# A change to a kernel

A Trainium2 kernel in raw Bass. Each change is traced through the code before it is run; then its result is given, and at the end why.

## The inputs

From the reference program:

~~~python
D_MODEL = 1024
BATCH = 1
SEQ = 256
DEPTH = 2
HEAD_DIM = 64
CHUNK = 64
FOX_HEADS = 4
FOX_BLOCK = 128
GLA_HEADS = 4
GLA_LOWRANK = 16
GLA_TAU = 16.0
RET_HEADS = 4
ROPE_THETA = 10000.0
SSD_HEADS = 8
SSD_GROUPS = 2
SSD_STATE = 64
SSD_CONV = 4
SSD_INNER = SSD_HEADS * HEAD_DIM
SSD_CONV_CH = SSD_INNER + 2 * SSD_GROUPS * SSD_STATE
FOX_W = FOX_HEADS * HEAD_DIM
GLA_W = GLA_HEADS * HEAD_DIM
RET_W = RET_HEADS * HEAD_DIM
N_BRANCH = 4
FFN_HIDDEN = ((8 * D_MODEL + 3 * 256 - 1) // (3 * 256)) * 256
NORM_EPS = 1e-6
IN_SPLITS = (FOX_W, FOX_W, FOX_W, FOX_HEADS,
             GLA_W, GLA_W, GLA_W, GLA_LOWRANK, GLA_W,
             RET_W, RET_W, RET_W, RET_W,
             SSD_INNER, SSD_CONV_CH, SSD_HEADS,
             N_BRANCH * D_MODEL)
N_IN = sum(IN_SPLITS)
N_BRANCHES = 4
BRANCH_WIDTH = D_MODEL // N_BRANCHES
MOBA_HEADS = 4
MOBA_HEAD_DIM = BRANCH_WIDTH // MOBA_HEADS
MOBA_BLOCK = 256
MOBA_TOPK = 3
Q_BLOCK = 128
CONV_WIDTH = 3
DIFF_HEADS = 4
def setup_inputs(seed=0):
    out = dict(first_inputs(seed))
    for name, value in second_inputs(seed + 1).items():
        if name != "x":
            out[name + "_2"] = value
    return out
def setup_inputs(seed=0):
    import zlib
    import numpy as np
    out = dict(_drawn_inputs(seed))
    spreads = {}
    factors = {'fox_qn': 3.825,
     'fox_kn': 5.695,
     'gla_norm': 2.858,
     'ret_norm': 2.851,
     'ssd_conv_b': 3.059,
     'diff_lambda_2': 2.89,
     'ssd_norm': 2.985,
     'diff_subln_g_2': 3.668,
     'pool_scale_2': 2.999,
     'ffn_norm_g_2': 2.861}
    for name, (base, spread) in spreads.items():
        noise = np.random.default_rng([zlib.crc32(name.encode()), seed]).standard_normal(out[name].shape)
        drawn = base * np.exp(spread * noise) if base else spread * noise
        out[name] = jnp.asarray(drawn.astype(out[name].dtype))
    for name, factor in factors.items():
        out[name] = (out[name] * factor).astype(out[name].dtype)
    return out
~~~

## The kernel

This version passes the check below. Parts that the changes do not touch are left out, as marked.

~~~python
import math
from contextlib import ExitStack
import numpy as np
import concourse.bass as bass
from concourse import mybir
F32 = mybir.dt.float32
# ... lines 7 to 12 stand in the diff
P = 128
D = 1024
S = 256
KT = D // P
NT = S // P
# ... lines 18 to 25 left out
FB = 256
RAW = 6
# ... lines 28 to 37 left out
def constants():
    a = np.arange(P)
    j, t = a[:, None], a[None, :]
    parts = [
# ... lines 42 to 45 left out
        ("clamp", np.concatenate([(j <= t) * BIG, np.full((P, P), BIG), (j <= t) * BIG], 1)),
# ... lines 47 to 55 left out
    at = 0
# ... lines 57 to 61 left out
    return np.eye(P, dtype=np.float32)
# ... lines 63 to 99 left out
    at, out = 0, []
# ... lines 101 to 123 left out
def block_chunks(wa, wb, wd):
    J = wa.shape[1] // FB
# ... lines 126 to 177 left out
def program(nc, a, out, stop=99):
    ctx = ExitStack()
    with ctx:
# ... lines 181 to 186 left out
        def sb(name, shape, dtype=F32, at=None):
            size = int(np.prod(shape[1:])) * 4
            if at is None:
                at = top[0]
                top[0] += size + (-size) % 32
                assert top[0] <= base + room, (name, top[0] - base, room)
            return nc.alloc_sbuf_tensor_at(name, shape, dtype, offset=at)
        ring_at = top[0]
        raw = sb("raw", [P, RAW, 2048])
        lo = sb("w_lo", [P, RAW, 2048], F32R, at=ring_at)
# ... lines 197 to 200 left out
        u_at = top[0]
# ... lines 202 to 204 left out
        ghi = sb("ghi", [P, 2, NT, P], F32R, at=u_at)
        glo = sb("glo", [P, 2, NT, P], F32R, at=u_at + 2048)
        ghi2 = sb("ghi2", [P, 2, NT, P], F32R, at=u_at + 16384)
# ... lines 208 to 213 stand in the diff
        y = sb("y", [P, D], at=u_at + 11264)
        y_hi = sb("y_hi", [P, D], F32R, at=u_at + 11264)
        y_lo = sb("y_lo", [P, D], F32R, at=u_at + 28672)
# ... lines 217 to 335 left out
        bank = [ctx.enter_context(nc.psum_tensor(f"bank{i}", [P, 512], F32)) for i in range(8)]
# ... lines 337 to 341 left out
        def sem(name):
            return ctx.enter_context(nc.semaphore(name))
        full = [sem(f"bank_full{i}") for i in range(8)]
        free = [sem(f"bank_free{i}") for i in range(8)]
        raw_full = [sem(f"raw_full{i}") for i in range(RAW)]
        hi_ready = sem("hi_ready")
        lo_ready = sem("lo_ready")
        w_used = sem("w_used")
        half_done = sem("half_done")
        up_done = sem("branch_half_done")
        x_loaded, cst_loaded, par_loaded = sem("x_loaded"), sem("cst_loaded"), sem("par_loaded")
        narrow_rounded, narrow_split, glab_loaded = sem("narrow_rounded"), sem("narrow_split"), sem("glab_loaded")
        ident_loaded, bias_loaded = sem("ident_loaded"), sem("bias_loaded")
        par2_loaded, rows_out, bias_in, fgain_in, stored = (sem(n) for n in
            ("par2_loaded", "bias_rows_out", "bias_in", "final_gain_in", "stored"))
        narrow_loaded, tiles_set = sem("narrow_loaded"), sem("constant_tiles_set")
        tri_ready = sem("triangles_ready")
        strips_zeroed = sem("strips_zeroed")
        angles_ready, rot_ready, rates_ready = sem("angles_ready"), sem("rotary_ready"), sem("rates_ready")
        lam_summed, lam_exp = sem("lambda_sums"), sem("lambda_exp")
        first_in = [sem(f"first_weights_in{i}") for i in range(3)]
# ... lines 363 to 368 stand in the diff
        rows_gained = sem("rows_gained")
        pick_ready = sem("pick_ready")
        gather_hi = sem("gather_hi")
        normal_out, slots_zeroed, places_ready, slots_filled = (sem(n) for n in
            ("normal_rows_out", "slots_zeroed", "places_ready", "slots_filled"))
        pulsed = sem("pool_pulsed")
        rows_normal, root_ready = sem("rows_normal"), sem("final_root_ready")
        y_rounded, squared, base_ready, gained, inverse_ready, scaled = (sem(n) for n in
            ("last_rows_rounded", "final_squares", "final_base_ready", "final_columns_gained", "final_inverse_ready", "final_columns_scaled"))
        slot_in, xg_in, y_out, rows_back, x_summed = (sem(n) for n in
            ("slot_in", "gathered_rows_in", "expert_rows_out", "expert_rows_back", "x_summed"))
        moe_gain_in = sem("moe_gain_in")
        dve_link, act_link, pool_link = sem("vector_link"), sem("scalar_link"), sem("pool_link")
# ... lines 382 to 385 left out
                     moba_exp=4, moba_p=4, conv_in=1, dif_exp=8, dif_p=4, kq2_hi=4, y_split=1, d_ss=1, d_rstd=1, y_dif=1, y_conv=1,
                     y_hi_b=4, merged_b=8, whole_b=4, m_hi_b=4)
        T = {name: sem(name) for name in STEPS}
# ... lines 389 to 395 stand in the diff
        def up_banks(k, n, br):
            if k[0] == "mix1":
                return ((0, 1), (2, 3), (X[0], X[1]), (X[2], X[3]))[br]
# ... lines 399 to 408 left out
        def claim(key, *banks, streamed=False):
            for b in banks:
                uses[b] += 1
                USE[key, b] = uses[b]
                if not streamed:
                    fulls[b] += 1
                    FULL[key, b] = fulls[b]
# ... lines 416 to 425 left out
        for k in phases:
            XREADY.append(last_x)
            if k[0] == "norm":
                for i in range(4):
                    claim(k, X[i])
                continue
            CH[k] = c
            if k[0] in ("mix1", "mix2"):
# ... lines 434 to 446 left out
                if k[0] == "mix1":
                    for i in range(1, ny):
                        claim((k, "yT", i), X[i % 4])
                    for n in range(2):
                        for br in range(4):
                            claim((k, "up", n, br), *up_banks(k, n, br), streamed=True)
# ... lines 453 to 455 left out
                for i in range(4):
                    claim((k, "mT", i), mbank(k, i))
                claim((k, "out"), 0, 1, 2, 3, streamed=True)
                HALF[k, "out"] = len(HALF) + 1
                c += 2 * nb + ny + 4
                last_x = [(b, USE[(k, "out"), b] + 1) for b in range(4)]
            else:
                J = FFJ[k[0]]
                FFB[k] = ffb
                if k[0] == "moe":
                    claim((k, "logits"), X[0])
                    claim((k, "router"), X[0])
                    claim((k, "rank"), X[1])
                    claim((k, "gather"), 2, 3)
                    u0, f0 = list(uses), list(fulls)
                    for j in range(J):
                        claim((k, "U", j), j % 2, streamed=True)
                        if j == J - 1:
                            claim((k, "next"), 2, 3)
                        claim((k, "T", j), j % 2)
                    claim((k, "D"), X[0], X[1], streamed=True)
                    JU, JF = [m - n for m, n in zip(uses, u0)], [m - n for m, n in zip(fulls, f0)]
                    HALF[k, "last"] = len(HALF) + 1
                    claim((k, "turned"), X[2])
                    for b in (2, 3):
                        uses[b], fulls[b] = uses[b] - 1, fulls[b] - 1
                    claim((k, "scatter"), X[3], 2, 3, X[2])
                    c += 2
                else:
# ... lines 485 to 491 stand in the diff
                    ffb += 2 * J
                    last_x = [(b, USE[(k, "D"), b] + 1) for b in X]
        END = c
        READY = dict(zip(phases, XREADY))
# ... lines 496 to 501 stand in the diff
            return USE[key, b] + 1
        def fl(key, b):
            return FULL[key, b]
# ... lines 505 to 510 left out
        def branch_sem(k, j):
            return (w_used, CH[k] + 32 + j // 4 + 1) if j % 4 == 3 else (up_done, UPS[k, j])
# ... lines 513 to 516 left out
        def walk(eng, J, u0, tr, u1, dn, middle=None, late=lambda: None):
            u0(0, 0, 0)
            u1(0, 0, 1)
            u0(1, 0, 2)
            tr(0, 0)
            u1(1, 0, 3)
            dn(0, 0, 4)
            n = (J - 3) // 2
            def blocks(first, end):
                with eng.Fori(first, end) as it:
                    for j in (1, 2):
                        u0(j + 1, it, 2 + 3 * j)
                        tr(j, it)
                        u1(j + 1, it, 3 + 3 * j)
                        dn(j, it, 4 + 3 * j)
            if middle is None:
                blocks(0, n)
            else:
                blocks(0, n // 2)
                middle()
                blocks(n // 2, n)
            for j in range(1 + 2 * n, J - 1):
                u0(j + 1, 0, 2 + 3 * j)
                tr(j, 0)
                u1(j + 1, 0, 3 + 3 * j)
                dn(j, 0, 4 + 3 * j)
            late()
            tr(J - 1, 0)
            dn(J - 1, 0, 3 * J - 1)
        def job_walk(eng, J, first, last, u0, tr, u1, dn, behind, late, after=lambda j: None):
# ... lines 547 to 584 left out
        def _(sp):
            def fetch_first():
                for i in range(4):
                    w = slice(512 * i, 512 * i + 512)
                    sp.dma_start(raw[:, 0, w], a["wdense"][0][:, w]).then_inc(first_in[i] if i < 3 else raw_full[0], 16)
                sp.dma_start(wsm[:, :, :, :].rearrange("p l k n -> p (l k n)"), a["narrow"]).then_inc(narrow_loaded, 16)
                sp.dma_start(gw2[0:16, :, :], a["gla_w2"].rearrange("l r n -> r l n")).then_inc(narrow_loaded, 16)
            def fetch(c, src, e=0, per=0):
# ... lines 593 to 598 stand in the diff
                if c == 2:
                    sp.dma_start(cst[:, :], a["cst"]).then_inc(cst_loaded, 16)
                if c == 0:
# ... lines 602 to 607 stand in the diff
            def job(e, expert, before):
                for o in range(per):
                    fetch(c0 - 1 + o, chunk(before, per - 1) if o == 1 else chunk(expert, max(o - 1, 0)), e, per)
            for n in range(per - 1):
                fetch(c0 + n, a["wexpert"][0, n])
            sp.wait_ge(routed, 1)
            nj = sp.value_load(jobs_i[0:1, MORE + 1:MORE + 2], min_val=NE, max_val=NE + MORE)
            with sp.Fori(1, NE) as e:
                job(e, e, e - 1)
            with sp.If(nj > NE):
                with sp.Fori(NE, nj) as e:
                    before, expert = (sp.value_load(jobs_i[0:1, bass.ds(e - NE + i, 1)], min_val=0, max_val=NE - 1) for i in range(2))
                    job(e, expert, before)
            before = sp.value_load(jobs_i[0:1, bass.ds(nj - NE, 1)], min_val=0, max_val=NE - 1)
            fetch(c0 - 1, chunk(before, per - 1), nj, per)
            for t in range(NT):
                for n in (1, 0):
                    if n == 1:
                        sp.wait_ge(norm_h, t + 1)
                    else:
                        sp.wait_ge(scaled, t + 1)
                    sp.dma_start(out[t * P:t * P + P, n * 512:n * 512 + 512], hrow[:, t, n * 512:n * 512 + 512]).then_inc(stored, 16)
            sp.wait_ge(stored, 16 * 2 * NT)
        @block.tensor
        def _(pe):
            mm = nc.tensor.matmul
            ident = ident_t[:, :]
            def tr(dst, src):
                return nc.tensor.transpose(dst, src, ident)
            def gemm_half(banks, c, k0, start, stop, it=0, middle=lambda: None):
                s, h = c % RAW, c % HI
# ... lines 639 to 688 left out
            def transposes_to(key, b, srcs):
                pe.wait_ge(free[b], use(key, b))
                for i, src in enumerate(srcs):
                    last = tr(bank[b][:, i * P:(i + 1) * P], src)
                last.then_inc(full[b], 1)
# ... lines 694 to 702 left out
            def next_norm(k):
                if k in NEXT and NEXT[k][2] != "moe":
                    norm(NEXT[k], (0, 1))
# ... lines 706 to 710 left out
            def values_across(key, b, pblk, v0, pairs=2):
# ... lines 712 to 715 left out
                last.then_inc(full[b], 1)
            def scores(hs, cols, lhs, rhs, start, done):
                for n, (a, b) in enumerate(((0, 0), (1, 0), (0, 1))):
                    for h in hs:
                        last = mm(bank[X[h]][:, cols], lhs(h, a), rhs(h, b), start=start and n == 0, stop=n == 2 and (start or done))
                        if n == 2 and done:
                            last.then_inc(full[X[h]], 1)
# ... lines 723 to 892 left out
            def attend2(k, pos):
# ... lines 894 to 958 left out
                elif pos in (16, 21):
                    b, key = X[2], (k, f"dy{0 if pos == 16 else 1}")
                    pe.wait_ge(free[b], use(key, b))
                    for t in range(NT):
                        last = tr(bank[b][:, t * S:t * S + P], oT2[:, t * P:t * P + P])
                    last.then_inc(full[b], 1)
            def mixer(k):
# ... lines 966 to 971 left out
                def branch_pair(br):
# ... lines 973 to 979 left out
                    for n in range(2):
                        banks = up_banks(k, n, br)
                        for b in banks:
                            pe.wait_ge(free[b], use((k, "up", n, br), b))
# ... lines 984 to 996 left out
                def branches():
                    c = c0 + 2 * nb
                    for j in range(4 * ny):
# ... lines 1000 to 1004 left out
                        if starts:
                            for b in banks:
                                pe.wait_ge(free[b], use((k, "up", n, br), b))
# ... lines 1008 to 1022 left out
                for pos in range(2 * nb):
                    n, half = divmod(pos, 2)
                    banks = [gbank(n, t, k) for t in range(NT)]
                    if half == 0:
                        for b in banks:
                            pe.wait_ge(free[b], use((k, "gemm", n), b))
                    gemm_half(banks, c0 + pos_step(k, pos), 4 * half, half == 0, half == 1,
                              middle=(lambda: rest_of_norm(k)) if pos == 0 else (lambda: merged_columns(0)) if not first and pos == 25 else lambda: None)
# ... lines 1031 to 1035 left out
                    if pos == 1 and k == phases[1]:
                        b = X[3]
                        pe.wait_ge(bias_loaded, 16 * 3)
                        pe.wait_ge(free[b], use("bias_rows", b))
                        mm(bank[b][0:8, 0:384], tab[0:33, :], onehot[0:33, :], start=True, stop=True).then_inc(full[b], 1)
# ... lines 1041 to 1056 left out
                for b in range(4) if first else range(2):
                    pe.wait_ge(free[b], use((k, "out"), b))
                def other_columns():
                    for b in (2, 3):
                        pe.wait_ge(free[b], use((k, "out"), b))
                for i in range(4):
                    pe.wait_ge(free[mbank(k, i)], ev((k, "mT", i), mbank(k, i)))
                    gemm_rows((0, 1, 2, 3), c, lambda kk, t: (mhi[:, 2 * i + kk, t * P:t * P + P], mlo[:, 2 * i + kk, t * P:t * P + P]),
                              i == 0, i == 3, by_half=i == 3, by_columns=i == 0 and not first,
                              middle=(lambda: next_norm(k)) if i == 3 else (lambda: merged_columns(1)) if i == 1
                              else other_columns if i == 0 and not first else lambda: None)
                    c += 1
            def feed_forward(k, J):
                c0 = CH[k]
                def up(j, it, c, half):
                    if j == 0:
                        for i in (2, 3) if half else (0,):
                            pe.wait_ge(free[X[i]], ev(("norm", k[1], k[0]), X[i]))
# ... lines 1075 to 1103 stand in the diff
            def gather(k):
                pe.wait_ge(rows_gained, NT)
                pe.wait_ge(pick_ready, 1)
                for i in range(2):
                    b = 2 + i
                    pe.wait_ge(free[b], use((k, "gather"), b))
# ... lines 1110 to 1113 left out
                    last.then_inc(full[b], 1)
            def scatter(k, J, nj):
                last = nj - 1
                def turned():
                    b = X[2]
                    pe.wait_ge(pick_ready, 2)
                    pe.wait_ge(free[b], use((k, "turned"), b))
                    for t in range(NT):
                        done = tr(bank[b][:, t * P:t * P + P], pick_g[:, t, :])
                    done.then_inc(full[b], 1)
                def spread(n):
# ... lines 1125 to 1127 left out
                    for b, t, half in SCATTER:
                        if half == n:
                            pe.wait_ge(free[b], use((k, "scatter"), b) + JU[b] * last)
                            mm(bank[b][:, :], pick_t[:, t, :], y_hi[:, n * 512:n * 512 + 512], start=True, stop=False)
                            mm(bank[b][:, :], pick_t[:, t, :], y_lo[:, n * 512:n * 512 + 512], start=False, stop=True).then_inc(full[b], 1)
# ... lines 1133 to 1155 left out
            def expert_job(k, J, e, first, last):
                c0, per = CH[k] - 1, 3 * J
                def up(j, it, c, half):
                    b = j % 2
                    if half == 0:
                        pe.wait_ge(free[b], use((k, "U", j), b) + 2 * it + JU[b] * e)
                    if j == 0:
                        pe.wait_ge(free[2 + half], ev((k, "gather"), 2 + half) + JU[2 + half] * e)
                    s, h = (c0 + c) % RAW, (c0 + c) % HI
                    pe.wait_ge(lo_ready, c0 + c + 1 + 6 * it + per * e)
                    for m in range(4):
                        kt, w = 4 * half + m, slice(m * 512, m * 512 + 512)
                        mm(bank[b][:, :], xhi[:, kt, 0:P], hi[:, h, w], start=kt == 0, stop=False)
                        mm(bank[b][:, :], xlo[:, kt, 0:P], hi[:, h, w], start=False, stop=False)
                        last = mm(bank[b][:, :], xhi[:, kt, 0:P], lo[:, s, w], start=False, stop=kt == KT - 1)
                    last.then_inc(w_used, 1)
                def next_rows():
                    pe.wait_ge(xg_in, 16 * e + 16)
                    for i in range(2):
                        b = 2 + i
                        pe.wait_ge(free[b], use((k, "next"), b) + JU[b] * e)
                        for m in range(4):
                            last = tr(bank[b][:, m * P:m * P + P], xg[:, (4 * i + m) * P:(4 * i + m + 1) * P])
                        last.then_inc(full[b], 1)
                def turn(j, it):
                    b = j % 2
                    if last and j == J - 1:
                        return
                    turn_block(j, it)
                def turn_block(j, it):
                    b = j % 2
                    pe.wait_ge(free[b], use((k, "T", j), b) + 2 * it + JU[b] * e)
                    tr(bank[b][:, 0:P], gprod[:, 0, 0:P])
                    tr(bank[b][:, P:2 * P], gprod[:, 0, P:2 * P]).then_inc(full[b], 1)
                def down(j, it, c):
                    if j == 0:
                        for b in (X[0], X[1]):
                            pe.wait_ge(free[b], use((k, "D"), b) + JU[b] * e)
# ... lines 1194 to 1198 left out
            for k, ready in zip(phases, XREADY):
# ... lines 1200 to 1206 left out
                else:
# ... lines 1208 to 1216 left out
                    last.then_inc(full[b], 1)
# ... lines 1218 to 1236 left out
        def _(act):
# ... lines 1238 to 1242 left out
            def go(dst, src, f, **kw):
                return nc.scalar.activation(dst, src, f, **kw)
# ... lines 1245 to 1350 left out
            def work1(k, pos):
# ... lines 1352 to 1422 left out
                elif pos == 20:
# ... lines 1424 to 1426 left out
                    go(kq[:, 0], E[:, 4:6, :], ACT.Copy).then_inc(T["kq_hi"], 1)
# ... lines 1428 to 1444 left out
            def work2(k, pos):
# ... lines 1446 to 1448 left out
                if pos in (2, 10):
                    key = (k, "aqk" if pos == 2 else "dqk")
                    for i, scale in ((0, 1.0), (2, 0.125 if pos == 2 else 32 ** -0.5)):
                        b = X[1 if i == 0 else 0]
                        wait_full(key, b)
                        go(kq2[:, i].rearrange("p a b -> p (a b)"), bank[b][:, :], ACT.Copy, scale=scale).then_inc(T["kq2_hi"], 1)
# ... lines 1455 to 1479 left out
            def round_y(k, i):
# ... lines 1481 to 1487 left out
                for j in range(2):
                    kt = 2 * i + j
                    src = ybT[:, j, :] if straight else bank[b][:, j * 256:j * 256 + 256]
# ... lines 1491 to 1532 left out
            def feed_forward(k, J):
                c0 = CH[k]
                def up_done(j, it, c):
                    conv(c0 + c + 2, it)
                    for t in range(NT):
                        act.wait_ge(w_used, c0 + c + 1 + 6 * it)
# ... lines 1539 to 1547 stand in the diff
                    b = 2 + i
                    act.wait_ge(full[b], fl((k, "gather"), b) + JF[b] * e)
                    go(xhi[:, 4 * i:4 * i + 4, 0:P], bank[b][:, :].rearrange("p (m n) -> p m n", m=4), ACT.Copy).then_inc(gather_hi, 1)
            def rows_done(k, J, o, e, by_half=False, halves=(0, 1)):
                for n in halves:
                    if by_half and n == 0:
                        act.wait_ge(half_done, HALF[k, "last"])
                    else:
                        act.wait_ge(w_used, CH[k] - 1 + o + 1 + 3 * J * e)
                    if by_half:
                        go(y_hi[:, n * 512:n * 512 + 512], bank[X[n]][:, :], ACT.Copy).then_inc(y_rounded, 1)
                    else:
                        go(y[:, n * 512:n * 512 + 512], bank[X[n]][:, :], ACT.Copy).then_inc(free[X[n]], 1)
            def expert_job(k, J, e, first, last):
                c0, per = CH[k] - 1, 3 * J
                def down(j, it, c):
                    if not (last and j == J - 2):
                        conv(c0 + c + 2, it, e, per)
                def up_done(j, it, c):
# ... lines 1567 to 1570 left out
                    go(silu[:, 0, :], bank[j % 2][:, 0:FB], ACT.Silu).then_inc(silu_done, 1)
                def turn(j, it):
                    b = j % 2
                    act.wait_ge(full[b], fl((k, "T", j), b) + it + JF[b] * e)
                    go(ghi[:, :, j % 2, :], bank[b][:, 0:FB].rearrange("p (a b) -> p a b", a=2), ACT.Copy).then_inc(ghi_done, 1)
                    if j == 0 and not first:
                        rows_done(k, J, 1, e, halves=(1,))
                job_walk(act, J, first, last, lambda j, it, c: conv(c0 + c + 2, it, e, per), turn, up_done, down, lambda: None, lambda: gathered(k, e + 1))
# ... lines 1579 to 1592 left out
            for k, ready in zip(phases, XREADY):
# ... lines 1594 to 1600 left out
                else:
                    def normalised(t):
                        act.wait_ge(rows_gained, t + 1)
                        go(hnorm[:, t, :], hrow[:, t, :], ACT.Copy, scale=nstat[:, 4 + t:5 + t]).then_inc(rows_normal, 1)
# ... lines 1605 to 1623 left out
                    for t in range(NT):
                        act.wait_ge(gained, t + 1)
                        act.wait_ge(inverse_ready, t + 1)
                        go(hrow[:, t, 0:512], hrow[:, t, 0:512], ACT.Copy, scale=inverse2[:, t:t + 1]).then_inc(scaled, 1)
# ... lines 1628 to 1630 left out
        def _(dve):
# ... lines 1632 to 1637 left out
            def conv(c, it=0, eo=0, per=0):
# ... lines 1639 to 1641 left out
                V.tensor_tensor(lo[:, c % RAW, :], raw[:, c % RAW, :], hi[:, c % HI, :].bitcast(F32),
                                ALU.subtract).then_inc(lo_ready, 1)
            def conv_first(i):
# ... lines 1645 to 1649 left out
                V.tensor_tensor(lo[:, 0, w], raw[:, 0, w], hi[:, 0, w].bitcast(F32), ALU.subtract).then_inc(first_lo if i < 3 else lo_ready, 1)
            def lo_tiles(b, hi_sem, hi_val, i, gain, row=lambda kt, part: (xhi, xlo)[part][:, kt, :]):
                dve.wait_ge(hi_sem, hi_val)
                for j in range(2):
                    kt = 2 * i + j
                    src = bank[b][:, j * 256:j * 256 + 256]
# ... lines 1656 to 1761 left out
            def convolve(k, i):
# ... lines 1763 to 1765 left out
                src = [bank[b][:, j * 256:j * 256 + 256] for j in range(2)]
# ... lines 1767 to 1785 left out
            def split_kq(k, key, n, i, b, scale=None):
                dve.wait_ge(T["kq_hi"], at("kq_hi", k[1], n))
                h, src = kq[:, i].rearrange("p a b -> p (a b)").bitcast(F32), bank[b][:, :]
# ... lines 1789 to 2031 left out
            def mixer(k):
# ... lines 2033 to 2044 left out
                def last_sums(n):
                    dve.wait_ge(T[added], at(added, l, 4 * n + 4 if first else 2 * n + 6))
                    for t in range(NT):
                        b = up_banks(k, n, 3)[t]
                        dve.wait_ge(free[b], ev((k, "up", n, 3), b))
                        m = u[:, t, n * 512:n * 512 + 512]
                        V.tensor_tensor(m, m, gates[:, t, 3072 + n * 512:3072 + n * 512 + 512], ALU.add).then_inc(T[name], 1)
                def split_merged(half):
                    for i in (2 * half, 2 * half + 1):
                        b, done = mbank(k, i), "m_hi" if first else "m_hi_b"
                        dve.wait_ge(T[done], at(done, l, i + 1))
                        V.scalar_tensor_tensor(out=mlo[:, 2 * i:2 * i + 2, :], in0=bank[b][:, :].rearrange("p (j t) -> p j t", j=2), scalar=0.5,
                                               in1=mhi[:, 2 * i:2 * i + 2, :].bitcast(F32), op0=ALU.mult, op1=ALU.subtract).then_inc(free[b], 1)
# ... lines 2058 to 2113 left out
            def feed_forward(k, J):
                c0, f0 = CH[k], FFB[k]
                def down(j, it, c):
                    if j < J - 1:
                        conv(c0 + c + 2, it)
                def up_done(j, it, c):
                    conv(c0 + c + 2, it)
# ... lines 2121 to 2126 stand in the diff
                    for t in range(NT):
# ... lines 2128 to 2135 stand in the diff
                    last = V.tensor_scalar(pick[:, t, :], C("slots"), jobpos[:, t, 0:1], nstat[:, 4 + t:5 + t], ALU.is_equal, ALU.mult)
                last.then_inc(pick_ready, 1)
            def pick_last(k, e):
# ... lines 2139 to 2145 left out
            def gathered(k, e, halves=(0, 1)):
                for i in halves:
                    b, rows = 2 + i, slice(4 * i, 4 * i + 4)
                    dve.wait_ge(gather_hi, 2 * e + i + 1)
                    V.tensor_tensor(xlo[:, rows, 0:P], bank[b][:, :].rearrange("p (m n) -> p m n", m=4),
                                    xhi[:, rows, 0:P].bitcast(F32), ALU.subtract).then_inc(free[b], 1)
            def scattered(k, e):
                dve.wait_ge(x_summed, 4 * NT)
                for n in range(2):
                    half = slice(n * 512, n * 512 + 512)
                    dve.wait_ge(y_rounded, n + 1)
                    V.tensor_tensor(y_lo[:, half], bank[X[n]][:, :], y_hi[:, half].bitcast(F32), ALU.subtract).then_inc(free[X[n]], 1)
# ... lines 2158 to 2160 left out
                for b, t, n in BY_ROWS:
                    half = slice(n * 512, n * 512 + 512)
                    dve.wait_ge(full[b], fl((k, "scatter"), b) + JF[b] * e)
# ... lines 2164 to 2174 left out
            def expert_job(k, J, e, first, last):
                c0, per, f0 = CH[k] - 1, 3 * J, FFB[k]
                def down(j, it, c):
# ... lines 2178 to 2187 left out
                def up_done(j, it, c):
# ... lines 2189 to 2196 left out
                    V.tensor_tensor(gprod[:, 0, :], bank[j % 2][:, FB:2 * FB], silu[:, 0, :], ALU.mult).then_inc(free[j % 2], 1)
                    if last and j == J - 1:
                        V.tensor_tensor(*halves[1], ALU.subtract).then_inc(lo_ready, 1)
                def turn(j, it):
                    dve.wait_ge(ghi_done, f0 + j + 1 + 2 * it + J * e)
                    V.tensor_tensor(glo[:, :, j % 2, :], bank[j % 2][:, 0:FB].rearrange("p (a b) -> p a b", a=2),
                                    ghi[:, :, j % 2, :].bitcast(F32), ALU.subtract).then_inc(free[j % 2], 1)
# ... lines 2204 to 2361 left out
        def _(pool):
            G = nc.gpsimd
# ... lines 2364 to 2368 left out
            def load(dst, src):
                pool.dma_start(dst, src).then_inc(par2_loaded, 16)
# ... lines 2371 to 2375 left out
            def mix1(k):
                l, c0 = k[1], CH[k]
                G.memset(zs[:, :, :, :].bitcast(F32), 0.0).then_inc(strips_zeroed, 1)
                if l == 0:
# ... lines 2380 to 2385 left out
                    G.tensor_copy(strip_one[:, 0:3], C("strip")).then_inc(tri_ready, 1)
                for n in (3, 4):
                    for t in range(NT):
                        pool.wait_ge(free[gbank(n, t)], ev((k, "gemm", n), gbank(n, t)))
                if l == 0:
                    pool.wait_ge(rot_ready, 1)
                for t in range(NT):
# ... lines 2393 to 2396 left out
                    G.tensor_tensor(t0, x1, cs, ALU.mult)
                    G.tensor_tensor(t1, x2, sn, ALU.mult)
                    link(G.tensor_tensor(t2, x1, sn, ALU.mult))
                    link(G.tensor_tensor(x1, t0, t1, ALU.subtract))
                    link(G.tensor_tensor(t0, x2, cs, ALU.mult))
                    last = G.tensor_tensor(x2, t2, t0, ALU.add)
# ... lines 2403 to 2406 left out
                for r in range(2):
                    for t in range(NT):
                        xs = u[:, t, U1["xbc"] + 256 * r:U1["xbc"] + 256 * r + 256].rearrange("p (h d) -> p h d", d=HD)
                        last = G.tensor_tensor(dx[:, r, t, :].rearrange("p (h d) -> p h d", d=HD), xs,
                                               heads8[:, l, 8 + 4 * r:12 + 4 * r].unsqueeze(2).to_broadcast([P, 4, HD]), ALU.mult)
                    last.then_inc(T["ssd_dx"], 1)
            def merge(k):
                l, first = k[1], k[0] == "mix1"
                name = "merged" if first else "merged_b"
                for n, br in ((0, 1), (0, 2), (1, 1), (1, 2)) if first else ((0, 1), (1, 1), (0, 2), (1, 2)):
                    for t in range(NT):
                        b0, b = up_banks(k, n, 0)[t], up_banks(k, n, br)[t]
                        if br == 1:
                            pool.wait_ge(free[b0], ev((k, "up", n, 0), b0))
                        else:
                            pool.wait_ge(T[name], at(name, l, (4 if first else 2) * n + t + 1))
# ... lines 2423 to 2428 stand in the diff
                pool.dma_start(normal_rows.rearrange("(t p) d -> p t d", p=P), hnorm[:, :, :]).then_inc(normal_out, 16)
                pool.wait_ge(slots_zeroed, 16 + 16 * MORE)
                pool.wait_ge(places_ready, 1)
# ... lines 2432 to 2437 left out
                def fetch_rows(e):
                    pool.dma_start(slot_i[:, :], slot_rows[bass.ds(e * P, P), 0:1]).then_inc(slot_in, 16)
                    pool.wait_ge(slot_in, 16 * e)
                    G.tensor_tensor(pulse[:, 1:2], pulse[:, 0:1], pulse[:, 0:1], ALU.add).then_inc(pulsed, 1)
                    pool.indirect_dma_start(xg[:, :], None, normal_rows, bass.IndirectOffsetOnAxis(slot_i[:, 0:1], 0)).then_inc(xg_in, 16)
                def job(e, first, last):
# ... lines 2444 to 2449 left out
                    if last:
                        G.tensor_tensor(pulse[:, 1:2], pulse[:, 0:1], pulse[:, 0:1], ALU.add).then_inc(pulsed, 1)
                    else:
                        if not first:
                            for b in (2, 3):
                                pool.wait_ge(full[b], fl((k, "next"), b) + JF[b] * (e - 1))
# ... lines 2456 to 2464 left out
                for b, t, n in SCATTER[0:NT]:
                    pool.wait_ge(free[b], ev((k, "scatter"), b) + JU[b] * (nj - 1))
                    G.tensor_tensor(hrow[:, t, 0:512], x[:, t, 0:512], fgain[:, 0:512], ALU.mult).then_inc(gained, 1)
            for k, ready in zip(phases, XREADY):
# ... lines 2469 to 2476 left out
                elif k[0] == "norm" and k[2] == "moe":
# ... lines 2478 to 2480 left out
                    for t in range(NT):
                        G.tensor_tensor(hrow[:, t, :], x[:, t, :], mgain[:, :], ALU.mult).then_inc(rows_gained, 1)
                    G.memset(pulse[:, :], 0.0)
                    G.memset(back[0][:, 0, :], 0.0)
                    link(G.memset(zero_i[:, :], 0))
# ... lines 2486 to 2491 left out
                    for b, v in ready:
                        pool.wait_ge(free[b], v)
                    pool.dma_start(glab[:, :], a["gla_b"][k[1]].partition_broadcast(P)).then_inc(glab_loaded, 16)
# ... lines 2495 to 2500 stand in the diff
                        pool.wait_ge(full[X[2]], fl((k, "dy1"), X[2]))
                        pool.dma_start(mgain[:, :], a["ffn_norm_g_2"][k[1]].partition_broadcast(P)).then_inc(moe_gain_in, 16)
FFJ = {"ffn1": FH1 // FB, "ffn2": FH1 // FB, "moe": FH2 // FB}
# ... lines 2504 to 2536 left out
~~~

## The check

Each version is built for the chip and then run in the instruction-level simulator with its race detector on. The run must end, and the outputs must be finite and agree with the reference within bounds. A version can fail by a data race, a semaphore race, a deadlock, NaN or inf, wrong values, a read of memory that it has not written, or a refusal by the build. The simulator fills memory that was never written with NaN and refuses most reads of bytes that still belong to an earlier tile.

## Change 1, to the kernel above

~~~diff
--- before.py
+++ after.py
@@ -7,6 +7,7 @@
 F32R = mybir.dt.float32r
 I32 = mybir.dt.int32
 U32 = mybir.dt.uint32
+U16 = mybir.dt.uint16
 ALU = mybir.AluOpType
 ACT = mybir.ActivationFunctionType
 AX = mybir.AxisListType.X
@@ -208,6 +209,11 @@
         glo2 = sb("glo2", [P, 2, NT, P], F32R, at=u_at + 16384 + 2048)
         silu = sb("silu", [P, NT, FB], at=u_at + 4096)
         gprod = sb("gprod", [P, NT, FB], at=u_at + 6144)
+        gprod_h = sb("gprod_h", [P, NT, FB, 2], U16, at=u_at + 6144)
+        planes = sb("planes", [P, NT, 2 * FB], U16, at=u_at + 12288)
+        planes_t = sb("planes_t", [P, NT, 4, P], U16, at=u_at + 14336)
+        gturn = sb("gturn", [P, NT, 2, P], at=u_at + 28672)
+        gturn_h = sb("gturn_h", [P, NT, 2, P, 2], U16, at=u_at + 28672)
         pick = sb("pick", [P, NT, P], at=u_at + 8192)
         pick_g = sb("pick_g", [P, NT, P], at=u_at + 9216)
         pick_t = sb("pick_t", [P, NT, P], F32R, at=u_at + 10240)
@@ -363,6 +369,8 @@
         first_hi, first_lo = sem("first_weights_hi"), sem("first_weights_lo")
         norm_rstd, norm_h, norm_hi = sem("norm_rstd"), sem("norm_rows"), sem("norm_hi")
         silu_done, ghi_done = sem("silu_done"), sem("gated_hi")
+        planes_out, planes_in = sem("planes_out"), [sem(f"planes_in{t}") for t in range(NT)]
+        gturn_ready, glo_done = sem("gated_turned"), sem("gated_lo")
         route_m, route_e = sem("route_max"), sem("route_exp")
         chosen_ready, routed = sem("chosen_ready"), sem("routed")
         router_rounded, router_split = sem("router_rounded"), sem("router_split")
@@ -389,7 +397,7 @@
         def at(name, l, n=1):
             return l * STEPS[name] + n
         uses, fulls = [0] * 8, [0] * 8
-        USE, FULL, CH, FFB, HALF = {}, {}, {}, {}, {}
+        USE, FULL, CH, FFB, HALF, TURN = {}, {}, {}, {}, {}, {}
         UPS = {}
         def gbank(n, t, k=None):
             return 2 * ((n + (k is not None and k[0] == "mix2")) % 2) + t
@@ -485,7 +493,9 @@
                     for j in range(J):
                         for t in range(NT):
                             claim((k, "U", j), 2 * (j % 2) + t, streamed=True)
-                            claim((k, "T", j), 2 * (j % 2) + t)
+                            if j == J - 1:
+                                claim((k, "T", j), 2 * (j % 2) + t)
+                    TURN[k] = len(TURN) * NT * (J - 1)
                     claim((k, "D"), *X, streamed=True)
                     HALF[k, "D"] = len(HALF) + 1
                     c += 3 * J
@@ -496,6 +506,8 @@
         NEXT = dict(zip(phases, phases[1:]))
         def gated(j):
             return (ghi2, glo2) if j % 2 else (ghi, glo)
+        def turn_no(k, j, t, it=0):
+            return TURN[k] + NT * j + t + 1 + 2 * NT * it
         def use(key, b):
             return USE[key, b]
         def ev(key, b):
@@ -593,6 +605,7 @@
                 if c >= RAW:
                     sp.wait_ge(w_used, c - RAW + 1 + per * e)
                 sp.dma_start(raw[:, c % RAW, :], src).then_inc(raw_full[c % RAW], 16)
+            TURNS = {CH[k] + (1 if j == 0 else 3 * j): (k, j) for k in TURN for j in range(FFJ[k[0]] - 1)}
             for t in range(NT):
                 sp.dma_start(x[:, t, :], a["x"][0, t * P:t * P + P, :]).then_inc(x_loaded, 16)
             for c in range(END - 2):
@@ -602,6 +615,11 @@
                     fetch_first()
                 else:
                     fetch(c, a["wdense"][c])
+                    if c - RAW in TURNS:
+                        k, j = TURNS[c - RAW]
+                        for t in range(NT):
+                            sp.wait_ge(planes_out, turn_no(k, j, t))
+                            sp.dma_start_transpose(planes_t[:, t], planes[:, t, :]).then_inc(planes_in[t], 16)
             c0, per = END - 2, 3 * FFJ["moe"]
             def chunk(expert, n):
                 return a["wexpert"][bass.ds(expert, 1), n].rearrange("a p n -> (a p) n")
@@ -1075,29 +1093,30 @@
                     banks = [gbank(j, t) for t in range(NT)]
                     if half == 0:
                         for b in banks:
-                            pe.wait_ge(free[b], use((k, "U", j), b) + 2 * it)
+                            pe.wait_ge(free[b], use((k, "U", j), b) + it)
                     gemm_half(banks, c0 + c, 4 * half, half == 0, half == 1, it,
                               middle=(lambda: rest_of_norm(k)) if j == 0 and half == 0 else lambda: None)
-                def turn(j, it):
-                    if j < J - 1:
-                        turn_block(j, it)
-                def turn_block(j, it):
+                def turn_last():
+                    j = J - 1
                     for t in range(NT):
                         b = gbank(j, t)
-                        pe.wait_ge(free[b], use((k, "T", j), b) + 2 * it)
+                        pe.wait_ge(free[b], use((k, "T", j), b))
                         tr(bank[b][:, 0:P], gprod[:, t, 0:P])
                         tr(bank[b][:, P:2 * P], gprod[:, t, P:2 * P]).then_inc(full[b], 1)
                 def down(j, it, c):
                     if j == 0:
                         for b in X:
                             pe.wait_ge(free[b], use((k, "D"), b))
-                    for t in range(NT):
-                        b = gbank(j, t)
-                        pe.wait_ge(free[b], ev((k, "T", j), b) + 2 * it)
+                    if j < J - 1:
+                        pe.wait_ge(glo_done, turn_no(k, j, NT - 1, it))
+                    else:
+                        for t in range(NT):
+                            b = gbank(j, t)
+                            pe.wait_ge(free[b], ev((k, "T", j), b))
                     gh, gl = gated(j)
                     gemm_rows(X, c0 + c, lambda kk, t: (gh[:, kk, t, :], gl[:, kk, t, :]), j == 0, j == J - 1, it, by_half=j == J - 1,
-                              middle=lambda: turn_block(J - 1, 0) if j == J - 2 else next_norm(k) if j == J - 1 else None)
-                walk(pe, J, lambda j, it, c: up(j, it, c, 0), turn, lambda j, it, c: up(j, it, c, 1), down)
+                              middle=lambda: turn_last() if j == J - 2 else next_norm(k) if j == J - 1 else None)
+                walk(pe, J, lambda j, it, c: up(j, it, c, 0), lambda j, it: None, lambda j, it, c: up(j, it, c, 1), down)
             def finite_products(widths):
                 for n in widths:
                     mm(bank[X[3]][:, 0:n], C("ones"), cst[:, 0:n], start=True, stop=True)
@@ -1539,9 +1558,14 @@
                         go(silu[:, t, :], bank[gbank(j, t)][:, 0:FB], ACT.Silu, scale=nstat[:, 4 + t:5 + t]).then_inc(silu_done, 1)
                 def turn(j, it):
                     for t in range(NT):
-                        b = gbank(j, t)
-                        act.wait_ge(full[b], fl((k, "T", j), b) + it)
-                        go(gated(j)[0][:, :, t, :], bank[b][:, 0:FB].rearrange("p (a b) -> p a b", a=2), ACT.Copy).then_inc(ghi_done, 1)
+                        if j < J - 1:
+                            act.wait_ge(gturn_ready, turn_no(k, j, t, it))
+                            src = gturn[:, t]
+                        else:
+                            b = gbank(j, t)
+                            act.wait_ge(full[b], fl((k, "T", j), b))
+                            src = bank[b][:, 0:FB].rearrange("p (a b) -> p a b", a=2)
+                        go(gated(j)[0][:, :, t, :], src, ACT.Copy).then_inc(ghi_done, 1)
                 walk(act, J, lambda j, it, c: conv(c0 + c + 2, it) if c else None, turn, up_done, lambda j, it, c: conv(c0 + c + 2, it))
             def gathered(k, e):
                 for i in range(2):
@@ -2121,6 +2145,8 @@
                     for t in range(NT):
                         b = gbank(j, t)
                         dve.wait_ge(silu_done, f0 + 2 * j + t + 1 + 4 * it)
+                        if j > 0:
+                            dve.wait_ge(planes_out, turn_no(k, j - 1, t, it))
                         V.scalar_tensor_tensor(out=gprod[:, t, :], in0=bank[b][:, FB:2 * FB], scalar=nstat[:, 4 + t:5 + t],
                                                in1=silu[:, t, :], op0=ALU.mult, op1=ALU.mult).then_inc(free[b], 1)
                 def turn(j, it):
@@ -2128,8 +2154,11 @@
                         b = gbank(j, t)
                         dve.wait_ge(ghi_done, f0 + 2 * j + t + 1 + 4 * it)
                         gh, gl = gated(j)
-                        V.tensor_tensor(gl[:, :, t, :], bank[b][:, 0:FB].rearrange("p (a b) -> p a b", a=2),
-                                        gh[:, :, t, :].bitcast(F32), ALU.subtract).then_inc(free[b], 1)
+                        if j < J - 1:
+                            V.tensor_tensor(gl[:, :, t, :], gturn[:, t], gh[:, :, t, :].bitcast(F32), ALU.subtract).then_inc(glo_done, 1)
+                        else:
+                            V.tensor_tensor(gl[:, :, t, :], bank[b][:, 0:FB].rearrange("p (a b) -> p a b", a=2),
+                                            gh[:, :, t, :].bitcast(F32), ALU.subtract).then_inc(free[b], 1)
                 walk(dve, J, lambda j, it, c: conv(c0 + c + 2, it), turn, up_done, down)
             def pick_first():
                 for t in range(NT):
@@ -2423,6 +2452,18 @@
                         pool.wait_ge(free[b], ev((k, "up", n, br), b))
                         m = u[:, t, n * 512:n * 512 + 512]
                         G.tensor_tensor(m, m, gates[:, t, br * 1024 + n * 512:br * 1024 + n * 512 + 512], ALU.add).then_inc(T[name], 1)
+            def turn_blocks(k):
+                for j in range(FFJ[k[0]] - 1):
+                    for t in range(NT):
+                        b = gbank(j, t)
+                        pool.wait_ge(free[b], ev((k, "U", j), b))
+                        G.tensor_copy(planes[:, t, :].rearrange("p (h n) -> p h n", h=2),
+                                      gprod_h[:, t].rearrange("p n h -> p h n")).then_inc(planes_out, 1)
+                    for t in range(NT):
+                        pool.wait_ge(planes_in[t], 16 * (turn_no(k, j, t) - t - 1) // NT + 16)
+                        if TURN[k] + j > 0:
+                            pool.wait_ge(glo_done, turn_no(k, j, t) - NT)
+                        G.tensor_copy(gturn_h[:, t], planes_t[:, t].rearrange("p (h m) n -> p m n h", h=2)).then_inc(gturn_ready, 1)
             def expert_jobs(k):
                 pool.dma_start(fgain[:, :], a["final_norm_g_2"].partition_broadcast(P)).then_inc(fgain_in, 16)
                 pool.wait_ge(rows_normal, NT)
@@ -2495,6 +2536,8 @@
                 elif k[0] == "mix1":
                     mix1(k)
                     merge(k)
+                elif k in TURN:
+                    turn_blocks(k)
                 elif k[0] == "mix2":
                     merge(k)
                     if k[1] == L1 - 1 and ("moe", k[1]) in phases:
~~~

### Trace

1. Hunks in order.
- U16 dtype is added.
- `gprod_h` aliases `gprod`. `planes` is at u_at+12288, `planes_t` at +14336, and `gturn`/`gturn_h` at +28672.
- Semaphores `planes_out`, `planes_in[0..1]`, `gturn_ready` and `glo_done` are added.
- `TURN` is added, and "T" is claimed only for block J-1. `turn_no` counts blocks.
- SP issues two transposes per block after weight chunk c.
- PE: the U wait becomes `+ it`, transposes remain only for J-1, and `down` waits on `glo_done`.
- ACT and DVE `turn` read `gturn` for j<J-1. The DVE `gprod` write waits on `planes_out`.
- Pool gets `turn_blocks`, called for phases in TURN.

2. Sizes. `planes` is 2·512·2 = 2048 bytes, 12288..14336. `planes_t` is 2·4·128·2 = 2048, 14336..16384, and `ghi2` begins at 16384. `gturn` is 2·2·128·4 = 2048, 28672..30720, inside the range `y_lo` already names. `gprod` holds 6144..8192 and `pick` starts at 8192. `y` (11264..15360) and `y_lo` overlap the new names but belong to the expert phase, which is claimed after the dense ones. The new buffers take explicit offsets, so `top` does not grow.

3. Layout. `planes[p, h*256+n]` is half h of gprod column n. The transpose in blocks of 128 gives `planes_t[q, m4, p] = planes[p, 128*m4+q]`, with m4 = 2h+m. `"p (h m) n -> p m n h"` with h=2 puts both halves of column 128m+q, token p, next to each other. Viewed as fp32, `gturn[q, t, m, p]` equals what `tr` put at bank columns 128m+p. Do the halves survive the copy? Both sides are uint16, and values below 65536 are exact even through fp32. The `[P,2,P]` shape matches `gh[:, :, t, :]`.

4. Legality. Pool touches SBUF only. The transpose is issued from SP, has a 2-byte element, 128 partitions and an SBUF destination; the Trainium skill's DMA page asks for these. It lists bf16 and fp16 as examples of the 2-byte type; uint16 has the same width. Slot offsets are multiples of 1024 above a base that `sb` pads to 32. Could a second transposing stream corrupt it? The only transposes printed are on SP. Whether the builder takes the 3-D destination is not decided by a printed line, though the element counts agree (128·512).

5. Bank counts. J = FH1/FB is unseen; from FFN_HIDDEN = 2816 it would be 11. Blocks j and j+2 share a bank, and one iteration of `blocks` covers two blocks, so one use per bank per iteration: `use(U,j)+it` is right. DVE's `up_done` gives one `free` per U, and the early `turn` no longer gives one. Block J-1 keeps both claims, its PE `full` and its DVE `free`. No "T" wait for an earlier block remains on PE or ACT.

6. Numbers. First phase: TURN=0, j=0 gives turn_no 1 and 2. j=1, it=1 gives 0+2+t+1+4 = 7+t, which is block 3: correct. With J=11 the last turned block is 9 and gives 19, 20; the second phase starts from TURN=20. The `planes_in[t]` wait is `16*(TURN+2j)//2+16`: j=0 gives 16, j=9 gives 160, and the second phase's j=0 gives 176. Each t has its own semaphore, and block j+1's transpose is issued only after Pool has consumed block j, so two DMAs never share a count in flight. ffn1 and ffn2 have the same J in FFJ, so multiplying by `len(TURN)` is sound.

7. WAR on `gprod`. The old guard was PE order (tr(j) ahead of u1(j+1)). Now Pool is the reader, and DVE waits `planes_out >= turn_no(k, j-1, t, it)` before block j. For j=0 of a later phase, the last reader was PE's `turn_last`, ahead of later matmuls whose `w_used` ACT awaits before silu. Closed.

8. WAR on `planes`. Pool writes block j+1 only after waiting `planes_in` for both t of block j; full counts mean the DMA is finished with them. On `planes_t`: SP issues transpose(j+1,t) after `planes_out(j+1,t)`. That Pool instruction follows the gturn copies of block j, each Q7 core works in order, and completion needs all eight cores, so the older reads are over. Both Pool copies stay within their partitions, so no cross-core hazard arises.

9. WAR on `gturn`. Pool waits `glo_done >= turn_no - NT`, which is DVE's read of the same t in block j-1. DVE itself waited for `ghi_done`, ACT's read. At a phase start the value names the previous phase's block J-2. For the very first block the wait is skipped; nothing earlier used it.

10. WAR on `ghi/glo`: removing PE's tr(j) removed an ordering. Could ACT write gated(j) while PE still reads it for down(j-2)? ACT turn(j) comes after ACT up_done(j), which waits `w_used` for u1(j). PE order is ..., dn(j-2), u0(j+1-1), ..., where block j's second half is issued after dn(j-2).

11. Correcting the order in step 10: PE runs dn(j-2), u0(j), u1(j), dn(j-1). Matmuls complete in program order, so `w_used` at u1(j) covers dn(j-2). Likewise `silu`: ACT turn(j) waits both `gturn_ready`, which follows DVE's gprod(j), before up_done(j+1) rewrites silu.

12. PE `down(j)` waits for t=1 of `glo_done`; VectorE is strict FIFO, so t=0 is also done, and `ghi_done` is behind both.

13. Deadlock question: SP waits on planes_out(j) after fetch(p+6), where p is 1 for j=0 and 3j otherwise, relative to CH. fetch(p+6) needs chunk p used: PE u1(j), with no need of turn j. planes_out(j) needs gprod(j), whose DVE and ACT `up_done` first convert p+2, already fetched. Turn(j) on DVE/ACT is preceded by conversion of 4+3j = p+4 (j=0: chunk 4, below p+6 = 7). So nothing on the chain needs chunk p+7. The last transposes are tied to c = CH+3J, the first chunk of the next phase. The phase list is unseen, but a mixer with dense chunks must follow for that chunk to lie below END-2. Pool's gturn(j) wait on glo_done(j-1) precedes DVE's gprod(j) in DVE order; no cycle.

14. Reuse of the u region. Mixer data is last read by PE ahead of the FFN matmuls, and planes are written after those. The next mixer's writers follow PE gemms, which follow down(J-2) and hence `glo_done`; Pool reads and transposes are behind that. Aliases in lines 217 to 335 are left out and cannot be judged.

15. Pool phase order. `elif k in TURN` catches only dense FFN keys; "norm" and "moe" keys are absent from TURN. Later Pool work starts after block J-2, before PE's last down needs anything from it.

16. Weighing. Every count, slot guard and dependency chain examined closes. The riskiest new access is SP's transpose into `planes_t` over Pool's previous reads, closed by `sp.wait_ge(planes_out, turn_no(k, j, t))`. Remaining doubt lies in unseen aliases and the builder's view of the transpose operands. The forecast is a pass.

Verdict before the run: it passes the check (chance of passing: 77 in 100).

### Result

The version read memory that it had not written, or went out of bounds.

~~~text
RuntimeError: Attempt to read data for sbuf tensor gprod_h_63 (id: 21) accessed memory that's potentially conflicting with
  - gprod_62 (line 194, 
~~~

## Trying a fix

The message refuses a read through `gprod_h` of bytes that belong to `gprod`; 62 and 63 are suffixes of the tensor names, and line 194 is the allocation in `sb`. DVE writes block 0 with `out=gprod[:, t, :]` at u_at+6144. Pool then copies from `gprod_h[:, t]`, a separate tensor that the change allocated at the same offset. The semaphore order holds, but no instruction ever wrote `gprod_h`, so its bytes still belong to `gprod`. Step 1 notes the alias without drawing this. The same slip follows at `gturn`: Pool writes `gturn_h`, while ACT and DVE read `gturn`. The repair must keep one tensor for writer and reader and change only the element view. `.bitcast`, which the kernel already uses on `hi`, does that at Pool's two copies, and both twin allocations go.

~~~diff
--- before.py
+++ after.py
@@ -210,9 +210,7 @@
         silu = sb("silu", [P, NT, FB], at=u_at + 4096)
         gprod = sb("gprod", [P, NT, FB], at=u_at + 6144)
-        gprod_h = sb("gprod_h", [P, NT, FB, 2], U16, at=u_at + 6144)
         planes = sb("planes", [P, NT, 2 * FB], U16, at=u_at + 12288)
         planes_t = sb("planes_t", [P, NT, 4, P], U16, at=u_at + 14336)
         gturn = sb("gturn", [P, NT, 2, P], at=u_at + 28672)
-        gturn_h = sb("gturn_h", [P, NT, 2, P, 2], U16, at=u_at + 28672)
         pick = sb("pick", [P, NT, P], at=u_at + 8192)
         pick_g = sb("pick_g", [P, NT, P], at=u_at + 9216)
@@ -2459,10 +2457,11 @@
                         pool.wait_ge(free[b], ev((k, "U", j), b))
                         G.tensor_copy(planes[:, t, :].rearrange("p (h n) -> p h n", h=2),
-                                      gprod_h[:, t].rearrange("p n h -> p h n")).then_inc(planes_out, 1)
+                                      gprod[:, t, :].bitcast(U16).rearrange("p (n h) -> p h n", h=2)).then_inc(planes_out, 1)
                     for t in range(NT):
                         pool.wait_ge(planes_in[t], 16 * (turn_no(k, j, t) - t - 1) // NT + 16)
                         if TURN[k] + j > 0:
                             pool.wait_ge(glo_done, turn_no(k, j, t) - NT)
-                        G.tensor_copy(gturn_h[:, t], planes_t[:, t].rearrange("p (h m) n -> p m n h", h=2)).then_inc(gturn_ready, 1)
+                        G.tensor_copy(gturn[:, t, :, :].bitcast(U16).rearrange("p m (n h) -> p m n h", h=2),
+                                      planes_t[:, t].rearrange("p (h m) n -> p m n h", h=2)).then_inc(gturn_ready, 1)
             def expert_jobs(k):
                 pool.dma_start(fgain[:, :], a["final_norm_g_2"].partition_broadcast(P)).then_inc(fgain_in, 16)
~~~

Each buffer now has one owner: `gprod` is written and read under its own name, and so is `gturn`. Addresses, counts and waits stay as they were. The new risk is `.bitcast` to a narrower type, which must double the last dimension, 256 to 512 and 128 to 256; the printed uses keep the width. The first fault may also have hidden one in the transpose or its layout. The counts close when recounted, so a pass is more likely than not. Chance of passing: 66 in 100.

The patched version passed the check.

The run confirms that both copies pass with one tensor per buffer and a narrowing `.bitcast`, and the transpose, which the forecast held as a risk, raised no fault; the patched version was not run on a chip. The patch only quiets the check: addresses, bytes, layout and waits are those of the failing version. It gives up no overlap and no part of the change. The `gturn` hunk was not tested alone.

## Why change 1 failed

The message and the check's stated rule fit one reading: the simulator ties bytes to the tensor that wrote them and refuses most reads through another allocation over the same bytes, whatever the semaphores order. Before the change, the transposes on PE read `gprod` under the name that VectorE wrote.

The repair leaves every semaphore alone, so it satisfies the check without curing a disorder. By the code, a chip would read the intended bytes here: Pool waits `free[b]` at the "U" event, which the `gprod` write itself increments on completion, and both names have one address. Only the checker objects to this read.

The trace in hindsight. Step 3 is right about the layout but stops short. It states that "Viewed as fp32, `gturn[q, t, m, p]` equals what `tr` put at bank columns 128m+p", and so settles that the bytes agree without asking under which name they were written. Step 2 checked sizes, ranges and which phase uses the bytes, not which name writes them. Listing writers would have shown it: in the printed code neither `gprod_h` nor `gturn` has one.

The printed code already showed the safe form: `hi[:, c % HI, :].bitcast(F32)` and `xhi[:, rows, 0:P].bitcast(F32)` change type within one tensor, and `y_hi`, laid over `y`, is written as `y_hi` before it is read as `y_hi`.

Step 16 forecast a pass and called SP's transpose into `planes_t` the riskiest new access; the access refused was Pool's read of `gprod_h`. Its doubt about "unseen aliases" pointed away from the two printed ones. The counts were not at fault: the `planes_in` values 16, 160 and 176 of step 6 recount correctly for J=11, and the patched version passed with every wait unchanged.

To carry over. When a change adds a second tensor at an existing address to view data in another type, list the writer and the readers of each name: under this simulator, most reads through one name of data written through the other are refused even if ordering and layout are right, while a `bitcast` of the written tensor passed.
